# A change to a kernel

A Trainium2 kernel in Tile. Each change is traced through the code before it is run; then its result is given, and at the end why.

## The inputs

From the reference program:

~~~python
D_MODEL = 1024
BATCH = 1
SEQ = 1024
DEPTH = 1
RET_HEADS = 4
RET_DK = 256
RET_DV = 512
RET_CHUNK = 128
RET_QK_W = RET_HEADS * RET_DK
RET_V_W = RET_HEADS * RET_DV
ATT_GROUPS = ((128, 1), (512, 4), (2048, 16))
N_ATT_GROUPS = len(ATT_GROUPS)
ATT_HEADS_PER_GROUP = 4
ATT_HEAD_DIM = 128
ATT_GROUP_W = ATT_HEADS_PER_GROUP * ATT_HEAD_DIM
N_ATT_HEADS = N_ATT_GROUPS * ATT_HEADS_PER_GROUP
REL_BUCKETS = 32
REL_MAX_DIST = 2048
D_FF = 4 * D_MODEL
N_BRANCHES = 2
RMS_EPS = 1e-6
GN_EPS = 1e-5
ROPE_BASE = 10000.0
IN_SIZES = ([RET_QK_W, RET_QK_W, RET_V_W, RET_V_W]
            + [ATT_GROUP_W] * (3 * N_ATT_GROUPS)
            + [D_MODEL] * N_BRANCHES)
IN_COLS = sum(IN_SIZES)
IN_OFFSETS = [sum(IN_SIZES[:i + 1]) for i in range(len(IN_SIZES) - 1)]
kernel_name = "hybrid_retention_dilated_attn_block"
_drawn_inputs = setup_inputs
def setup_inputs(seed: int = 0) -> dict:
    key = jax.random.key(seed)
    ks = jax.random.split(key, 18)
    nrm = jax.random.normal
    f32 = jnp.float32
    return {
        "x": nrm(ks[0], (BATCH, SEQ, D_MODEL), f32),
        "c": nrm(ks[1], (BATCH, D_MODEL), f32),
        "w_ada": nrm(ks[2], (DEPTH, D_MODEL, 6 * D_MODEL), f32) * D_MODEL ** -0.5,
        "b_ada": nrm(ks[3], (DEPTH, 6 * D_MODEL), f32) * 0.02,
        "norm1_g": 1.0 + 0.02 * nrm(ks[4], (DEPTH, D_MODEL), f32),
        "w_in": nrm(ks[5], (DEPTH, D_MODEL, IN_COLS), f32) * D_MODEL ** -0.5,
        "rel_bias": nrm(ks[6], (REL_BUCKETS, N_ATT_HEADS), f32) * 0.5,
        "ret_gn_g": 1.0 + 0.02 * nrm(ks[7], (DEPTH, RET_V_W), f32),
        "ret_gn_b": 0.02 * nrm(ks[8], (DEPTH, RET_V_W), f32),
        "w_ret_out": nrm(ks[9], (DEPTH, RET_V_W, D_MODEL), f32) * RET_V_W ** -0.5,
        "w_att_out": nrm(ks[10], (DEPTH, ATT_GROUP_W, D_MODEL), f32) * ATT_GROUP_W ** -0.5,
        "w_o": nrm(ks[11], (DEPTH, D_MODEL, D_MODEL), f32) * D_MODEL ** -0.5,
        "norm2_g": 1.0 + 0.02 * nrm(ks[12], (DEPTH, D_MODEL), f32),
        "w_ff1": nrm(ks[13], (DEPTH, D_MODEL, D_FF), f32) * D_MODEL ** -0.5,
        "w_ff2": nrm(ks[14], (DEPTH, D_FF, D_MODEL), f32) * D_FF ** -0.5,
        "norm_f_g": 1.0 + 0.02 * nrm(ks[15], (D_MODEL,), f32),
    }
def setup_inputs(seed=0):
    import zlib
    import numpy as np
    out = dict(_drawn_inputs(seed))
    spreads = {}
    factors = {'norm1_g': 5.291,
     'ret_gn_g': 21.418,
     'ret_gn_b': 21.525,
     'norm2_g': 13.749,
     'norm_f_g': 21.063,
     'rel_bias': 14.762}
    for name, (base, spread) in spreads.items():
        noise = np.random.default_rng([zlib.crc32(name.encode()), seed]).standard_normal(out[name].shape)
        drawn = base * np.exp(spread * noise) if base else spread * noise
        out[name] = __import__('jax').numpy.asarray(drawn.astype(out[name].dtype))
    for name, factor in factors.items():
        out[name] = (out[name] * factor).astype(out[name].dtype)
    return out
~~~

## The kernel

This version passes the check below. Parts that the changes do not touch are left out, as marked.

~~~python
import math
from contextlib import ExitStack
import numpy as np
import concourse.bass as bass
import concourse.tile as tile
from concourse import mybir
from concourse._compat import with_exitstack
F32 = mybir.dt.float32
F32R = mybir.dt.float32r
AF = mybir.ActivationFunctionType
ALU = mybir.AluOpType
AX = mybir.AxisListType
P = 128
D = 1024
S = 1024
NK = D // P
H = 4
C = 128
NC = S // C
DV = 512
DFF = 4096
NEG = -1e30
RMS_EPS = 1e-6
GN_EPS = 1e-5
QSCALE = 128 ** -0.5
GROUPS = ((128, 1), (512, 4), (2048, 16))
GAMMA = [1.0 - 2.0 ** (-5.0 - h) for h in range(H)]
CS_ID = 0
CS_KDEC = 128
CS_QD = 132
CS_QD2 = 136
CS_ONE = 140
CS_MH = 141
CS_W = 149
VC_N1 = 0
VC_N2 = 8
VC_NF = 16
VC_BADA = 24
VC_GNG = 72
VC_GNB = 88
VC_W = 104
class Steps:
    def __init__(self, nc, pool, depth):
        self.nc, self.pool, self.depth = nc, pool, depth
        self.steps = []
    def add(self, body, loads=(), manual=False):
        self.steps.append((list(loads), body, manual))
    def run(self, pre):
# ... lines 49 to 52 left out
        def issue(hold=None):
            state["hold"] = hold or state["hold"]
            while state["issued"] < min(state["hold"], state["used"] + self.depth):
                i = state["issued"]
                raw = self.pool.tile([P, 1024], F32, tag="raw", name=f"raw{i}")
                nc.sync.dma_start(raw, flat[i][0])
                raws[i] = raw
                state["issued"] += 1
        results = [[] for _ in self.steps]
        def prepare(s, room):
# ... lines 63 to 65 left out
            while len(results[s]) < len(loads):
# ... lines 67 to 73 left out
                issue()
        pre(issue, lambda room: prepare(0, room), len(flat))
        for s, (loads, body, manual) in enumerate(self.steps):
            prepare(s, len(loads))
            mine = sum(getattr(p, "weight", False) for _, p in loads)
            args = [r for r in results[s] if r is not None]
            if manual:
                body(lambda room=3 - mine: prepare(s + 1, room), *args)
            else:
                prepare(s + 1, 3 - max(mine, 1))
                body(*args)
@with_exitstack
def block_kernel(ctx, tc, io, stop=None, dbg=None):
    nc = tc.nc
    ctx.enter_context(tc.manual_schedule())
    def fv(t):
        return t.bitcast(F32)
    dram = ctx.enter_context(tc.tile_pool(name="dram", bufs=1, space=bass.MemoryType.DRAM))
    cst = ctx.enter_context(tc.tile_pool(name="cst", bufs=1))
    wraw = ctx.enter_context(tc.tile_pool(name="wraw", bufs=3))
    whl = ctx.enter_context(tc.tile_pool(name="whl", bufs=3))
    psum = ctx.enter_context(tc.tile_pool(name="psum", bufs=2, space=bass.MemoryType.PSUM))
    def ps_mm(name):
        return psum.tile([P, 2, 512], F32, tag="mm", bufs=2, name=name)
    def ps_s(name, shape=(P, 512)):
        return psum.tile(list(shape), F32, tag="s", bufs=4, name=name)
    vec = cst.tile([P, VC_W], F32, name="vec")
    ct = cst.tile([P, CS_W], F32, name="ct")
    mods = cst.tile([P, 48], F32, name="mods")
    a1 = cst.tile([P, NK], F32, name="a1")
    a2 = cst.tile([P, NK], F32, name="a2")
# ... lines 105 to 109 left out
    def split_w(raw):
        hi = whl.tile([P, 1024], F32R, tag="wh", name=raw.name + "h")
        lo = whl.tile([P, 1024], F32R, tag="wl", name=raw.name + "l")
        nc.scalar.copy(hi, raw)
        nc.vector.tensor_sub(lo, raw, fv(hi))
        return hi, lo
    split_w.weight = True
    def mm3(outs, w, xs, first, last):
        wh, wl = w
        for o, (xh, xl) in zip(outs, xs):
            nc.tensor.matmul(o, wl, xh, start=first, stop=False)
        for o, (xh, xl) in zip(outs, xs):
            nc.tensor.matmul(o, wh, xl, start=False, stop=False)
        for o, (xh, xl) in zip(outs, xs):
            nc.tensor.matmul(o, wh, xh, start=False, stop=last)
    def wk(w, k):
        return w[0][:, k * P:(k + 1) * P], w[1][:, k * P:(k + 1) * P]
    r0 = ExitStack()
    right0 = r0.enter_context(tc.tile_pool(name="right0", bufs=1, side="right"))
    cb = right0.tile([P, 1024], F32, name="cb")
    hpool_ctx = ExitStack()
    hpool = hpool_ctx.enter_context(tc.tile_pool(name="hpool", bufs=1))
    hh = [hpool.tile([P, S], F32R, name=f"hh{k}") for k in range(NK)]
    hl = [hpool.tile([P, S], F32R, name=f"hl{k}") for k in range(NK)]
    def halves(h, l):
        return [(h[:, :512], l[:, :512]), (h[:, 512:], l[:, 512:])]
    hx = [halves(hh[k], hl[k]) for k in range(NK)]
    decay = right0.tile([P, H * C], F32, name="decay")
    cs = right0.tile([P, 2, S], F32, name="cossin")
    st_ctx = ExitStack()
    spool = st_ctx.enter_context(tc.tile_pool(name="spool", bufs=1))
    xt = [spool.tile([P, S], F32, name=f"xt{k}") for k in range(NK)]
    rb1 = spool.tile([P, S], F32, name="rb1")
    bias_d = [[dram.tile([P, 384], F32, name=f"biasd{g}_{a}") for a in range(4)] for g in range(3)]
    early = []
    def early_mod():
        i = len(early)
        if i < 16:
            t = spool.tile([P, 1024], F32, tag="em", bufs=9, name=f"em{i}")
            nc.sync.dma_start(t, io["w_ada"][(SC1, SH1)[i % 2] + i // 2])
            early.append(t)
    def rstd_rows(acc, name, pool):
        nb = acc.shape[1] // P
        ss = ps_s(name + "ss")
        for b in range(nb):
            nc.tensor.matmul(ss[:, b:b + 1], acc[:, b * P:(b + 1) * P], ones, start=True, stop=True)
        rs = pool.tile([P, 8], F32, tag="rs", bufs=2, name=name + "rs")
        nc.vector.tensor_scalar(rs[:, :nb], ss[:, :nb], 1.0 / D, RMS_EPS, op0=ALU.mult, op1=ALU.add)
        nc.gpsimd.tensor_tensor(rs[:, :nb], rs[:, :nb], mhalf[:, :nb], op=ALU.pow)
        return rs
    def rstd_bcast(rs, b0, nb, name):
        rb = ps_s(name + "rb")
        for b in range(nb):
            nc.tensor.matmul(rb[:, b * P:(b + 1) * P], rs[:, b0 + b:b0 + b + 1].to_broadcast([P, P]),
                             ident, start=True, stop=True)
        return rb[:, :nb * P]
    bs1 = spool.tile([P, NK], F32, name="bs1")
    rel = spool.tile([P, 12], F32, name="rel")
    onehot = spool.tile([P, 3 * 384], F32, name="onehot")
    rows = spool.tile([P, 12, 384], F32, name="rows")
    crow = spool.tile([P, S], F32, tag="sq", bufs=2, name="crow")[:1]
    orow = spool.tile([P, S], F32, tag="sq", bufs=2, name="orow")[:1, :P]
    acc1 = spool.tile([P, S], F32, name="acc1")
    first = {}
    def startup(issue, prepare, n_loads):
        first["release"] = lambda: issue(n_loads)
        nc.vector.memset(rel, 0.0)
        nc.vector.memset(rel[32:33], 1.0)
# ... lines 178 to 200 left out
        for k in range(NK):
            for j in ((slice(0, S),) if k < NK - 1 else (slice(0, 512), slice(512, S))):
                if k == 0:
                    nc.scalar.activation(acc1, xt[k], AF.Square)
                else:
                    sq = spool.tile([P, S], F32, tag="sq", bufs=2, name=f"sq{k}")
# ... lines 207 to 229 left out
    def bias_row(i):
        first[i] = ps_s(f"pb{i}")
        nc.tensor.matmul(first[i][:, :384], rel[:, i:i + 1].to_broadcast([P, P]),
                         onehot[:, (i // 4) * 384:(i // 4 + 1) * 384], start=True, stop=True)
    def bias_copy(i):
        nc.scalar.copy(rows[:, i, :], first.pop(i)[:, :384])
    def mod1_mul(k):
        for i in (SC1 + k, SH1 + k) if k < NK else ():
            t = early[2 * k + (i < SC1)]
            if k == 0 or i >= SC1 and k not in (3, 5, 7):
                nc.vector.scalar_tensor_tensor(t, t, 1.0, cb, op0=ALU.mult, op1=ALU.mult, accum_out=mods[:, i:i + 1])
            else:
                nc.gpsimd.tensor_mul(t, t, cb)
                first["sum", k] = first.get(("sum", k), []) + [(t, i)]
    def mod1_sum(k, n=2):
        while n > 0 and first.get(("sum", k)):
            n -= 1
            t, i = first["sum", k].pop(0)
            nc.scalar.activation(t, t, AF.Identity, accum_out=mods[:, i:i + 1])
    def mod1(k):
        mod1_mul(k)
        mod1_sum(k)
    def mod_prep(i):
        def prep(raw):
            nc.vector.scalar_tensor_tensor(raw, raw, 1.0, cb, op0=ALU.mult, op1=ALU.mult,
                                           accum_out=mods[:, i:i + 1])
            nc.vector.tensor_add(mods[:, i:i + 1], mods[:, i:i + 1], vec[:, VC_BADA + i:VC_BADA + i + 1])
        return prep
    def mod_load(i):
        return io["w_ada"][i], mod_prep(i)
    def h1_scale(k):
        sh = mods[:, SH1 + k:SH1 + k + 1]
        nc.vector.tensor_add(sh, sh, vec[:, VC_BADA + SH1 + k:VC_BADA + SH1 + k + 1])
        nc.vector.scalar_tensor_tensor(a1[:, k:k + 1], mods[:, SC1 + k:SC1 + k + 1], bs1[:, k:k + 1],
                                       vec[:, VC_N1 + k:VC_N1 + k + 1], op0=ALU.add, op1=ALU.mult)
        t = xt[k]
        nc.vector.scalar_tensor_tensor(t, t, a1[:, k:k + 1], rb1, op0=ALU.mult, op1=ALU.mult)
        nc.scalar.activation(hh[k], t, AF.Identity, bias=sh)
    def h1_low(k):
        nc.vector.scalar_tensor_tensor(hl[k], xt[k], mods[:, SH1 + k:SH1 + k + 1], fv(hh[k]),
                                       op0=ALU.add, op1=ALU.subtract)
    def proj_mm(ps, w, ks=range(NK)):
        outs = ps if isinstance(ps, list) else [ps[:, 0, :], ps[:, 1, :]]
        for k in ks:
            mm3(outs, wk(w, k), hx[k], k == 0, k == NK - 1)
    def proj_gen(ps, w):
        for k in range(NK):
            proj_mm(ps, w, [k])
            yield
    def at(gen, n, call):
        for i, _ in enumerate(gen):
            if i == n:
                call()
            yield
    def drain(gen):
        for _ in gen:
            pass
    def weave(main, n, fill, m, lag=0, rest=True):
        done = 0
        for i, _ in enumerate(main):
            while i >= lag and done * (n - lag) < (i + 1 - lag) * m:
                next(fill, None)
                done += 1
        if rest:
            drain(fill)
    ret_ctx = ExitStack()
    R = {}
    def open_ret():
        st_ctx.close()
        R["p"] = ret_ctx.enter_context(tc.tile_pool(name="ret", bufs=1, reuse_waits="tile"))
        R["state"] = R["p"].tile([P, 2, DV], F32, name="state")
        R["sh"] = R["p"].tile([P, 2, DV], F32R, name="stateh")
        R["sl"] = R["p"].tile([P, 2, DV], F32R, name="statel")
    def etile(name, dt=F32):
        return R["p"].tile([P, 1024], dt, tag="E", bufs=8, name=name)
    def vtile(name, dt=F32):
        return R["p"].tile([P, 1024], dt, tag="V", bufs=8, name=name)
    u_d = [dram.tile([P, S], F32, name=f"u{i}") for i in range(16)]
    hd = {}
    def new_head(h):
        hd.clear()
        hd["qk"] = R["p"].tile([P, 4, S], F32, tag="qk", name=f"qk{h}")
    def flat(ps):
        return ps.rearrange("p a b -> p (a b)")
    def rot1(h, i, ps, t=slice(0, S)):
        qk = hd["qk"]
        v = flat(ps) if t == slice(0, S) else ps
        nc.vector.tensor_mul(qk[:, 2 * i, t], v, cs[:, 0, t])
        nc.vector.tensor_mul(qk[:, 2 * i + 1, t], v, cs[:, 1, t])
    def rot2(h, i, ps):
        qk = hd["qk"]
        t3, t4 = vtile(f"t3_{h}{i}"), vtile(f"t4_{h}{i}")
        nc.vector.tensor_mul(t3, flat(ps), cs[:, 1, :])
        nc.vector.tensor_mul(t4, flat(ps), cs[:, 0, :])
        nc.gpsimd.tensor_sub(qk[:, 2 * i, :], qk[:, 2 * i, :], t3)
        nc.gpsimd.tensor_add(qk[:, 2 * i + 1, :], qk[:, 2 * i + 1, :], t4)
    def wv_prep(raw):
        hi, lo = etile(raw.name + "vh", F32R), etile(raw.name + "vl", F32R)
        nc.scalar.copy(hi, raw)
        nc.vector.tensor_sub(lo, raw, fv(hi))
        return hi, lo
    def jit_qk(h, c):
        p = R["p"]
        src = hd["qk"][:, :, c * C:(c + 1) * C]
        t = p.tile([P, 2, 4, C], F32R, tag="j", bufs=2, name=f"j{h}{c}")
        nc.scalar.copy(t[:, 0], src)
        nc.gpsimd.tensor_sub(t[:, 1], src, fv(t[:, 0]))
        hd["j", c] = t
    def s_kt(h, c):
        p = R["p"]
        t = hd["j", c]
        ps = ps_s(f"sT{h}{c}")
# ... lines 342 to 350 left out
        sm = p.tile([P, C], F32, tag="sm", bufs=1, name=f"sm{h}{c}")
        smh = p.tile([P, C], F32R, tag="smh", bufs=2, name=f"smh{h}{c}")
        sml = p.tile([P, C], F32R, tag="sml", bufs=2, name=f"sml{h}{c}")
# ... lines 354 to 359 left out
        if pk is not None:
            kd = ct[:, CS_KDEC + h:CS_KDEC + h + 1]
            kh = p.tile([P, 2, P], F32R, tag="kh", bufs=1, name=f"kh{h}{c}")
            kl = p.tile([P, 2, P], F32R, tag="kl", bufs=1, name=f"kl{h}{c}")
            nc.scalar.mul(kh, pk, kd)
            nc.vector.scalar_tensor_tensor(flat(kl), flat(pk), kd, fv(flat(kh)), op0=ALU.mult, op1=ALU.subtract)
            hd["k", c] = (kh, kl)
    def v_proj(h, wv):
        p = R["p"]
        vh, vl = [], []
        for c in range(0, NC, 2):
            for lst, n in ((vh, "vh"), (vl, "vl")):
                t = vtile(f"{n}{h}{c}", F32R)
                lst += [t[:, :DV], t[:, DV:]]
        hd["v"] = list(zip(vh, vl))
        for c in range(NC):
            ps = ps_s(f"v{h}{c}")
            tok = slice(c * C, (c + 1) * C)
            for k in range(NK):
# ... lines 379 to 382 left out
                nc.tensor.matmul(ps, hh[k][:, tok], w[0][:, ws], start=False, stop=k == NK - 1)
            nc.scalar.copy(vh[c], ps)
            nc.vector.tensor_sub(vl[c], ps, fv(vh[c]))
            if c in (4, 5):
                jit_qk(h, c - 4)
            if c == 6:
                s_kt(h, 0)
        hd["on"] = [etile(f"on{h}{e}") for e in range(4)]
    def on_T(h, c):
        po = ps_s(f"oT{h}{c}", (P, 4, P))
        on = hd["o", c]
        for e in range(4):
            nc.tensor.transpose(po[:, e, :], on[:, e * P:(e + 1) * P], ident)
        for e in range(4):
            nc.scalar.copy(hd["on"][e][:, c * C:(c + 1) * C], po[:, e, :])
    def u_final(h):
        for e in range(4):
            i = h * 4 + e
            t = hd["on"][e]
            nc.scalar.activation(t, t, AF.Identity, scale=vec[:, VC_GNG + i:VC_GNG + i + 1],
                                 bias=vec[:, VC_GNB + i:VC_GNB + i + 1])
            (nc.gpsimd if e % 2 == 0 else nc.vector).tensor_mul(t, t, hd["srg"][e])
            nc.sync.dma_start(u_d[i], t)
    def chunk(h, c, ahead, w=None):
# ... lines 407 to 412 left out
        ks = range(4 * (c % 2), 4 * (c % 2) + 4)
        vh, vl = hd["v"][c]
        st, sh, sl = R["state"], R["sh"], R["sl"]
        kvs = []
        if c < NC - 1:
            kh, kl = hd["k", c]
            for i in range(2):
                kv = ps_s(f"kv{h}{c}{i}")
                mm3([kv], (kh[:, i, :], kl[:, i, :]), [(vh, vl)], True, True)
                kvs.append(kv)
        proj_mm(hd["rgp"], hd["rgw"], ks[:2])
# ... lines 424 to 433 left out
        if c > 0:
            t = hd["j", c]
            for i in range(2):
                mm3([po], (t[:, 0, i, :], t[:, 1, i, :]), [(sh[:, i, :], sl[:, i, :])], i == 0, False)
        mm3([po], hd["s", c], [(vh, vl)], c == 0, True)
        if c < NC - 1:
            for i in range(2):
# ... lines 441 to 447 left out
        bn = p.tile([P, 6], F32, tag="bn", bufs=2, name=f"bn{h}{c}")
        ba = p.tile([P, 2], F32, tag="ba", bufs=2, name=f"ba{h}{c}")
        gr = p.tile([P, 1], F32, tag="gr", bufs=2, name=f"gr{h}{c}")
# ... lines 451 to 455 left out
        on = p.tile([P, DV], F32, tag="on", bufs=1, name=f"onm{h}{c}")
# ... lines 457 to 460 left out
    def head_tail(h):
        on_T(h, NC - 1)
        u_final(h)
    def wsplit(ap):
        return ap, split_w
# ... lines 466 to 508 left out
    def early_split(raw):
        hi = whl.tile([P, 1024], F32R, tag="wh", name=raw.name + "h")
        lo = whl.tile([P, 1024], F32R, tag="wl", name=raw.name + "l")
        nc.scalar.copy(hi, raw)
        first["w"] = hi, lo
        first["low"] = lambda: nc.vector.tensor_sub(lo, raw, fv(hi))
        return hi, lo
    early_split.weight = True
    def step_third(w):
        open_ret()
        new_head(0)
        rot1(0, 0, first["ps"][0])
        rot2(0, 0, first["ps"][1])
        for j, ps in enumerate(first["ps"][2]):
            rot1(0, 1, ps, slice(512 * j, 512 * j + 512))
# ... lines 524 to 526 left out
        def body(w):
            ps = ps_mm(f"qkp{h}{which}{i}")
            if which == 0 and i == 0:
                proj_mm(ps, w, range(0, 4))
                on_T(h - 1, NC - 1)
                proj_mm(ps, w, range(4, 8))
                u_final(h - 1)
                new_head(h)
            else:
                proj_mm(ps, w)
            (rot1, rot2)[i](h, which, ps)
# ... lines 538 to 540 left out
    def run_v(h):
        def body(*ws):
            v_proj(h, ws)
        return body
    for h in range(H):
        for which in range(2):
            for i in range(2):
                if h == 0 and (which, i) != (1, 1):
                    continue
                src = io["w_rq"] if which == 0 else io["w_rk"]
                steps.add(qk_step(h, which, i), [wsplit(src[2 * h + i])])
        steps.add(run_v(h), [(io["w_rv"][4 * h + j], wv_prep) for j in range(4)])
        for c in range(NC):
            steps.add((lambda h, c: lambda ahead, *w: chunk(h, c, ahead, *w))(h, c),
                      ([wsplit(io["w_rg"][4 * h + c // 2])] if c % 2 == 0 else []) + [mod_load(later_mods[8 * h + c])],
                      manual=True)
    A = {}
    att_ctx = ExitStack()
    right_ctx = ExitStack()
    def open_att():
        ret_ctx.close()
        r0.close()
        A["r1"] = right_ctx.enter_context(tc.tile_pool(name="right1", bufs=1, side="right", reuse_waits="tile"))
        A["p"] = att_ctx.enter_context(tc.tile_pool(name="att", bufs=1, reuse_waits="tile"))
    def ring(name, dt=F32R):
        return A["p"].tile([P, 1024], dt, tag="ring", bufs=8, name=name)
    GW = (1920, 1536, 1024)
    def pslice(g, t, blk):
        if g == 0:
            return (t[:, 0:128], 1) if blk == 0 else (t[:, 128 + 256 * (blk - 1):128 + 256 * blk], 2)
        if g == 1:
            r, n = blk // 2, blk % 2
            return (t[:, 384 * r:384 * r + 128], 1) if n == 0 else (t[:, 384 * r + 128:384 * r + 384], 2)
        return t[:, 128 * blk:128 * (blk + 1)], 1
    def tok(g, blk):
        if g == 0:
            return slice(128 * blk, 128 * blk + 128)
        if g == 1:
            r, n = blk // 2, blk % 2
            return slice(512 * n + r, 512 * n + r + 509, 4)
        return slice(blk, blk + 1017, 8)
    def keys(g, blk):
        if g == 0 and blk > 0:
            return slice(128 * (blk - 1), 128 * (blk + 1))
        if g == 1 and blk % 2 == 1:
            return slice(blk // 2, blk // 2 + 1021, 4)
        return tok(g, blk)
    SB = {
        0: [[1, 2], [3, 4], [5, 6], [7, 0]],
        1: [[1, 3], [5, 7], [0, 2, 4, 6]],
        2: [[0, 1, 2, 3], [4, 5, 6, 7]],
    }
    def bias_load(pair):
        bt = A["p"].tile([P, 1280], F32, tag="bias", name=f"bias{pair}")
        A["bias"] = bt
        for g in range(3):
            for a in range(2):
                src = bias_d[g][2 * pair + a]
                if g < 2:
                    dst = bt[:, 512 * g + 256 * a:512 * g + 256 * a + 256]
                    off, w = 127, 256
                else:
                    dst = bt[:, 1024 + 128 * a:1024 + 128 * a + 128]
                    off, w = 255, 128
                ap = bass.AP(tensor=src.tensor, offset=src.offset + off, ap=[[383, 128], [1, w]])
                nc.sync.dma_start(dst, ap)
    def bias_of(g, a, full):
        bt = A["bias"]
        if g < 2:
            b = bt[:, 512 * g + 256 * a:512 * g + 256 * a + 256]
            return b if full else b[:, 128:256]
        return bt[:, 1024 + 128 * a:1024 + 128 * a + 128]
    def att_q(pair, g, a, w, ps, is_q):
        t = "q" if is_q else "k"
        hi, lo = ring(f"{t}h{pair}{g}{a}"), ring(f"{t}l{pair}{g}{a}")
        if is_q:
            nc.scalar.mul(hi, flat(ps), QSCALE)
            nc.vector.scalar_tensor_tensor(lo, flat(ps), QSCALE, fv(hi), op0=ALU.mult, op1=ALU.subtract)
        else:
            nc.scalar.copy(hi, flat(ps))
            nc.vector.tensor_sub(lo, flat(ps), fv(hi))
        A[t, g, a] = (hi, lo)
    def scores_gen(pair, g, a):
        p = A["p"]
        (qh, ql), (kh, kl) = A["q", g, a], A["k", g, a]
        t = p.tile([P, GW[g]], F32, tag=f"P{g}", bufs=2, name=f"P{pair}{g}{a}")
        A["P", g, a] = t
        for bank in SB[g]:
            ps = ps_s(f"sc{pair}{g}{a}{bank[0]}")
            col = 0
            cols = []
            for blk in bank:
                n = pslice(g, t, blk)[1] * 128
                mm3([ps[:, col:col + n]], (qh[:, tok(g, blk)], ql[:, tok(g, blk)]),
                    [(kh[:, keys(g, blk)], kl[:, keys(g, blk)])], True, True)
                cols.append((col, n))
                col += n
            n = cols[0][1]
            if all(x[1] == n for x in cols):
                if g == 0:
                    b0 = bank[0]
                    out = t[:, 128 + 256 * (b0 - 1):128 + 256 * (b0 + 1)].rearrange("p (b x) -> p b x", b=2)
                elif g == 1:
                    r0_, o = bank[0] // 2, 128 * (bank[0] % 2)
                    out = t.rearrange("p (r x) -> p r x", r=4)[:, r0_:r0_ + len(bank), o:o + n]
                else:
                    out = t[:, 128 * bank[0]:128 * (bank[0] + 4)].rearrange("p (b x) -> p b x", b=4)
                nb = len(bank)
                nc.vector.tensor_add(out, ps[:, :col].rearrange("p (b x) -> p b x", b=nb),
                                     bias_of(g, a, n == 256)[:, None, :].to_broadcast([P, nb, n]))
            else:
                for blk, (c0, n) in zip(bank, cols):
                    nc.vector.tensor_add(pslice(g, t, blk)[0], ps[:, c0:c0 + n], bias_of(g, a, n == 256))
            yield
    def scores_end(pair, g, a):
        p, t, st = A["p"], A["P", g, a], A["st"]
        if g == 0:
            nc.vector.reduce_max(st[:, g, 0:1, a], t[:, 0:128], axis=AX.X)
            nc.vector.reduce_max(st[:, g, 1:8, a], t[:, 128:].rearrange("p (b x) -> p b x", b=7), axis=AX.X)
        elif g == 1:
            tv = t.rearrange("p (r x) -> p r x", r=4)
            sv = st[:, g].rearrange("p (r n) x -> p r n x", n=2)
            nc.vector.reduce_max(sv[:, :, 0, a], tv[:, :, 0:128], axis=AX.X)
            nc.vector.reduce_max(sv[:, :, 1, a], tv[:, :, 128:384], axis=AX.X)
        else:
            nc.vector.reduce_max(st[:, g, :, a], t.rearrange("p (b x) -> p b x", b=8), axis=AX.X)
        ng = p.tile([P, 8], F32, tag="ng", bufs=2, name=f"ng{pair}{g}{a}")
        nc.vector.tensor_scalar_mul(ng, st[:, g, :, a], -1.0)
        for blk in range(8):
            v = pslice(g, t, blk)[0]
            nc.scalar.activation(v, v, AF.Exp, bias=ng[:, blk:blk + 1], accum_out=st[:, g, blk, 2 + a:3 + a])
    def v_half(pair, g, j, w):
        ps = ps_mm(f"va{pair}{g}{j}")
        A["vps", g, j] = ps
        for half in range(2):
            for b in range(4):
                tk = tok(g, 4 * j + b)
                o = ps[:, b // 2, (b % 2) * 256:(b % 2) * 256 + 256]
                for k in range(4 * half, 4 * half + 4):
                    ws = slice((k % 4) * 256, (k % 4) * 256 + 256)
                    wh, wl = w[half][0][:, ws], w[half][1][:, ws]
                    nc.tensor.matmul(o, hl[k][:, tk], wh, start=k == 0 and b % 2 == 0, stop=False, skip_group_check=True)
                    nc.tensor.matmul(o, hh[k][:, tk], wl, start=False, stop=False, skip_group_check=True)
                    nc.tensor.matmul(o, hh[k][:, tk], wh, start=False, stop=k == NK - 1, skip_group_check=True)
                yield
    def v_out(pair, g, j):
        hi, lo = ring(f"vh{pair}{g}{j}"), ring(f"vl{pair}{g}{j}")
        ps = A["vps", g, j]
        for i in range(2):
            cs = slice(512 * i, 512 * i + 512)
            nc.scalar.copy(hi[:, cs], ps[:, i, :])
            nc.vector.tensor_sub(lo[:, cs], ps[:, i, :], fv(hi[:, cs]))
        A["v", g, j] = (hi, lo)
    def vblk(g, blk, a, i):
        t = A["v", g, blk // 4][i]
        o = (blk % 4) * 256 + a * 128
        return t[:, o:o + 128]
    def weights_gen(pair):
        p, st = A["p"], A["st"]
        rows = p.tile([36, 1024], F32, tag="rows", bufs=1, name=f"rows{pair}")
        stn = p.tile([P, 3, 8, 4], F32, tag="stn", name=f"stn{pair}")
        rp = {}
        for g in (1, 2):
            rp[g] = ps_mm(f"rp{pair}{g}")
            f = flat(rp[g])
            for b in range(8):
                nc.tensor.transpose(f[:4, b * 128:(b + 1) * 128], st[:, g, b, :], ident)
            nc.vector.tensor_copy(rows[32 * (g - 1):32 * (g - 1) + 4, :].rearrange("p (i r) -> p r i", r=4 * g),
                                  f[:4].rearrange("p (r i) -> p r i", r=4 * g))
            yield
        nc.vector.tensor_copy(stn[:, 0], st[:, 0])
        for g in (1, 2):
            pn = ps_s(f"pn{pair}{g}", (P, 8, 4))
            o = 32 * (g - 1)
            for b in range(8):
                nc.tensor.transpose(pn[:, b, :], rows[o:o + 4, b * 128:(b + 1) * 128], ident[o:o + 4, o:o + 4])
            nc.vector.tensor_copy(stn[:, g], pn)
        mx = p.tile([P, 8, 2], F32, tag="mx", name=f"mx{pair}")
        wt = p.tile([P, 3, 8, 2], F32, tag="wt", name=f"wt{pair}")
        pr = p.tile([P, 3, 8, 2], F32, tag="pr", name=f"pr{pair}")
        sm = p.tile([P, 8, 2], F32, tag="ssum", name=f"ssum{pair}")
        nc.vector.tensor_max(mx, stn[:, 0, :, 0:2], stn[:, 1, :, 0:2])
        nc.vector.tensor_max(mx, mx, stn[:, 2, :, 0:2])
        for g in range(3):
            nc.vector.tensor_sub(wt[:, g], stn[:, g, :, 0:2], mx)
        nc.scalar.activation(wt, wt, AF.Exp)
        for g in range(3):
            nc.vector.tensor_mul(pr[:, g], wt[:, g], stn[:, g, :, 2:4])
        nc.vector.tensor_add(sm, pr[:, 0], pr[:, 1])
        nc.vector.tensor_add(sm, sm, pr[:, 2])
        nc.vector.reciprocal(sm, sm)
        for g in range(3):
            nc.vector.tensor_mul(wt[:, g], wt[:, g], sm)
        A["w", 0] = wt[:, 0]
        yield
        for g in (1, 2):
            o = 32 * (g - 1)
            rp[g] = ps_mm(f"rq{pair}{g}")
            f = flat(rp[g])
            for b in range(8):
                nc.tensor.transpose(f[:2, b * 128:(b + 1) * 128], wt[:, g, b, :], ident)
            nc.scalar.copy(rows[o:o + 2, :], f[:2])
            yield
        wg = p.tile([P, 2, 8, 2], F32, tag="wg", name=f"wg{pair}")
        for g in (1, 2):
            pw = ps_s(f"pw{pair}{g}", (P, 8, 2))
            o = 32 * (g - 1)
            for b in range(8):
                nc.tensor.transpose(pw[:, b, :], rows[o:o + 2, tok(g, b)], ident[o:o + 2, o:o + 2])
            nc.vector.tensor_copy(wg[:, g - 1], pw)
        A["w", 1], A["w", 2] = wg[:, 0], wg[:, 1]
        yield
    def pscale(g, a):
        t, w = A["P", g, a], A["w", g]
        for blk in range(8):
            v = pslice(g, t, blk)[0]
            nc.vector.tensor_scalar_mul(v, v, w[:, blk, a:a + 1])
        A["scaled", g, a] = True
    PT = {
        0: [[(0, 0, 0), (1, 0, 0), (1, 1, 1), (2, 0, 1)], [(2, 1, 2), (3, 0, 2), (3, 1, 3), (4, 0, 3)],
            [(4, 1, 4), (5, 0, 4), (5, 1, 5), (6, 0, 5)], [(6, 1, 6), (7, 0, 6), (7, 1, 7)]],
        1: [[(2 * r, 0, 2 * r), (2 * r + 1, 0, 2 * r), (2 * r + 1, 1, 2 * r + 1)] for r in range(4)],
        2: [[(4 * i + j, 0, 4 * i + j) for j in range(4)] for i in range(2)],
    }
    def pv_tr(pair, g, a, bank):
        p, t = A["p"], A["P", g, a]
        pt = ps_s(f"pt{pair}{g}{a}{bank[0]}")
        for i, (q, half, k) in enumerate(bank):
            nc.tensor.transpose(pt[:, i * 128:(i + 1) * 128], pslice(g, t, q)[0][:, half * 128:half * 128 + 128], ident)
        n = len(bank) * 128
        ph = p.tile([P, 512], F32R, tag="pth", bufs=3, name=f"pth{pair}{g}{a}{bank[0]}")
        pl = p.tile([P, 512], F32R, tag="ptl", bufs=3, name=f"ptl{pair}{g}{a}{bank[0]}")
        nc.scalar.copy(ph[:, :n], pt[:, :n])
        nc.vector.tensor_sub(pl[:, :n], pt[:, :n], fv(ph[:, :n]))
        return ph, pl
    def pv_mm(g, a, bank, pt, acc, seen):
        ph, pl = pt
        runs = []
        for i, (q, half, k) in enumerate(bank):
            if runs and runs[-1][2] == k and q == runs[-1][1] + runs[-1][3] and q % 4 != 0:
                runs[-1][3] += 1
            else:
                runs.append([i, q, k, 1])
        for i, q, k, n in runs:
            cs = slice(i * 128, (i + n) * 128)
            bk = q // 4
            o = acc[:, bk, (q % 4) * 128:(q % 4 + n) * 128]
            v = (vblk(g, k, a, 0), vblk(g, k, a, 1))
            first = bk not in seen
            seen.add(bk)
            nc.tensor.matmul(o, v[1], ph[:, cs], start=first, stop=False, skip_group_check=True)
            nc.tensor.matmul(o, v[0], pl[:, cs], start=False, stop=False, skip_group_check=True)
            nc.tensor.matmul(o, v[0], ph[:, cs], start=False, stop=True, skip_group_check=True)
    def pv_end(pair, g, a, acc):
        f = flat(acc)
        sumt = A["P", 0, a][:, :1024]
        if g == 0:
            nc.scalar.copy(sumt, f)
        else:
            r = 4 * g
            sv = sumt.rearrange("p (i r) -> p r i", r=r)
            nc.vector.tensor_add(sv, f.rearrange("p (r i) -> p r i", r=r), sv)
        if g == 2:
            h = 2 * pair + a
            ah = A["r1"].tile([P, S], F32R, tag="att", bufs=8, name=f"ah{h}")
            al = A["r1"].tile([P, S], F32R, tag="att", bufs=8, name=f"al{h}")
            nc.scalar.copy(ah, sumt)
            nc.vector.tensor_sub(al, sumt, fv(ah))
            A["att", h] = (ah, al)
    def pv(pair, g):
        items = [(a, bank) for a in range(2) for bank in PT[g]]
        accs = {}
        queue = []
        def mm(a, bank, pt):
            if a not in accs:
                accs[a] = (ps_mm(f"pv{pair}{g}{a}"), set())
            pv_mm(g, a, bank, pt, *accs[a])
            if bank is PT[g][-1]:
                pv_end(pair, g, a, accs[a][0])
        for a in range(2):
            assert ("scaled", g, a) in A
            del A["scaled", g, a]
        for a, bank in items:
            queue.append((a, bank, pv_tr(pair, g, a, bank)))
            yield
            if len(queue) == 3:
                mm(*queue.pop(0))
                yield
        for item in queue:
            mm(*item)
            yield
    def pv_n(g):
        return 4 * len(PT[g])
    combos = [(g, a) for g in range(3) for a in range(2)]
    def att_step(pair, i, is_q):
        g, a = combos[i]
        def body(*args):
            w = args[-1]
            ps = ps_mm(f"aq{pair}{i}{is_q}")
            gen = proj_gen(ps, w)
            if i == 0 and pair == 0 and is_q:
                for _ in range(4):
                    next(gen)
                on_T(H - 1, NC - 1)
                drain(gen)
                u_final(H - 1)
                open_att()
            elif i == 0 and pair == 1:
                gg = 1 if is_q else 2
                weave(at(gen, 5, args[0]), NK, pv(0, gg), pv_n(gg))
            elif i > 0 and is_q:
                last = combos[i - 1]
                weave(gen, NK, scores_gen(pair, *last), len(SB[last[0]]), lag=2)
            else:
                drain(gen)
            if i == 0 and is_q:
                A["st"] = A["p"].tile([P, 3, 8, 4], F32, tag="st", name=f"st{pair}")
                bias_load(pair)
            if i > 0 and not is_q:
                scores_end(pair, *combos[i - 1])
            att_q(pair, g, a, w, ps, is_q)
        return body
    def v_step(pair, g):
        def body(ahead, w0, w1):
            w = (w0, w1)
            h0, h1 = v_half(pair, g, 0, w), v_half(pair, g, 1, w)
            h1 = at(h1, 4, lambda: ahead(1))
            if g < 2:
                ahead(1)
            if g == 0:
                weave(h0, 8, scores_gen(pair, *combos[-1]), len(SB[2]), lag=4)
                scores_end(pair, *combos[-1])
                v_out(pair, g, 0)
                drain(h1)
            elif g == 1:
                wg = weights_gen(pair)
                weave(h0, 8, wg, 2, lag=3, rest=False)
                v_out(pair, g, 0)
                weave(h1, 8, wg, 4)
                for a in range(2):
                    pscale(0, a)
            else:
                weave(h0, 8, pv(pair, 0), pv_n(0))
                v_out(pair, g, 0)
                for gg in (1, 2):
                    for a in range(2):
                        pscale(gg, a)
                drain(h1)
            v_out(pair, g, 1)
        return body
    for pair in range(2):
        for i, (g, a) in enumerate(combos):
            for is_q, src in ((True, io["w_aq"]), (False, io["w_ak"])):
                steps.add(att_step(pair, i, is_q), [wsplit(src[g * 4 + 2 * pair + a])], manual=i == 0 and pair == 1)
        for g in range(3):
            j = (g * 2 + pair) * 2
            steps.add(v_step(pair, g), [wsplit(io["w_av"][j]), wsplit(io["w_av"][j + 1])], manual=True)
    G = {}
    gate_ctx = ExitStack()
    mh_ctx = ExitStack()
    def gate_step(b, i):
        def body(*args):
            w = args[-1]
            ps = ps_mm(f"gate{b}{i}")
            if b == 0 and i == 0:
                def last():
                    yield from pv(1, 1)
                    yield from pv(1, 2)
                weave(at(proj_gen(ps, w), 5, args[0]), NK, last(), pv_n(1) + pv_n(2))
                att_ctx.close()
                G["p"] = gate_ctx.enter_context(
                    tc.tile_pool(name="gates", bufs=1, side="right", reuse_waits="tile"))
            else:
                proj_mm(ps, w)
            t = G["p"].tile([P, S], F32, tag=f"g{b}", bufs=8, name=f"g{b}{i}")
            nc.scalar.activation(t, flat(ps), AF.Sigmoid)
            G[b, i] = t
            if b == 1 and i == 7:
                open_mh()
        return body
    for b in range(2):
        for i in range(8):
            steps.add(gate_step(b, i), [wsplit(io["w_gate"][8 * b + i])], manual=b == 0 and i == 0)
    def open_mh():
        hpool_ctx.close()
        G["mh"] = mh_ctx.enter_context(tc.tile_pool(name="mh", bufs=1, reuse_waits="tile"))
        nc.vector.scalar_tensor_tensor(a2, mods[:, SC2:SC2 + NK], 1.0, vec[:, VC_N2:VC_N2 + NK],
                                       op0=ALU.add, op1=ALU.mult)
        G["mp"] = mh_ctx.enter_context(tc.tile_pool(name="mp", bufs=1, reuse_waits="tile"))
    def mh(name):
        return G["mh"].tile([P, 512], F32R, tag="mh", bufs=32, name=name)
    def u_prep(h, e):
        def prep(raw):
            if h % 2 == 0:
                r = []
                for j in range(2):
                    s = raw[:, 512 * j:512 * j + 512]
                    hi, lo = mh(f"uh{h}{e}{j}"), mh(f"ul{h}{e}{j}")
                    nc.scalar.copy(hi, s)
                    nc.vector.tensor_sub(lo, s, fv(hi))
                    r.append((hi, lo))
            else:
                hi = A["r1"].tile([P, S], F32R, tag="att", bufs=8, name=f"uh{h}{e}")
                lo = A["r1"].tile([P, S], F32R, tag="att", bufs=8, name=f"ul{h}{e}")
                nc.scalar.copy(hi, raw)
                nc.vector.tensor_sub(lo, raw, fv(hi))
                r = halves(hi, lo)
            G["u", h, e] = r
        return prep
    def k4_mm(ps, w, f, xs):
        for k in range(4):
            mm3([ps[:, 0, :], ps[:, 1, :]], wk(w, 4 * f + k), xs[k], k == 0, k == 3)
    def att_out_step(j):
        def body(w):
            xs = [halves(*A["att", h]) for h in range(4)]
            for f in range(2):
                ps = ps_mm(f"ao{j}{f}")
                k4_mm(ps, w, f, xs)
                m = G[1, 2 * j + f]
                nc.vector.tensor_mul(m, m, flat(ps))
        return body
    def ret_out_step(h, j):
        def body(w):
            xs = [G["u", h, e] for e in range(4)]
            for f in range(2):
                i = 2 * j + f
                ps = ps_mm(f"ro{h}{j}{f}")
                k4_mm(ps, w, f, xs)
                m, sg = G[1, i], G[0, i]
                t = G["mp"].tile([P, S], F32, tag="rl", bufs=2, name=f"rt{h}{i}")
                nc.vector.tensor_mul(t, flat(ps), sg)
                (nc.vector if h == H - 1 else nc.gpsimd).tensor_add(m, m, t)
                if h == H - 1:
                    r = []
                    for hf in range(2):
                        s = m[:, 512 * hf:512 * hf + 512]
                        hi, lo = mh(f"mh{i}{hf}"), mh(f"ml{i}{hf}")
                        nc.scalar.copy(hi, s)
                        nc.vector.tensor_sub(lo, s, fv(hi))
                        r.append((hi, lo))
                    G["m", i] = r
            if h == H - 1 and j > 0:
                x1_load(2 * j - 2)
                x1_load(2 * j - 1)
        return body
    behind = []
    for j in range(4):
        steps.add(att_out_step(j), [wsplit(io["w_att_out"][j])] + behind)
        behind = [(u_d[j], u_prep(0, j))]
    for h in range(H):
        for j in range(4):
            steps.add(ret_out_step(h, j), [wsplit(io["w_ret_out"][4 * h + j])] + behind)
            behind = [(u_d[4 * (h + 1) + j], u_prep(h + 1, j))] if h + 1 < H else []
    def x1_load(f):
        t = G["p"].tile([P, S], F32, tag="g0", bufs=8, name=f"x1_{f}")
        nc.sync.dma_start(t, io["xT"][f])
        G["x1", f] = t
    def norm_acc(x, f, key, pool):
        n = x.shape[1]
        if f == 0:
            acc = pool.tile([P, 512], F32, tag="nacc", bufs=2, name=f"acc{key}")[:, :n]
            nc.scalar.activation(acc, x, AF.Square)
            G["acc", key] = acc
        else:
            sq = pool.tile([P, 512], F32, tag="nsq", bufs=2, name=f"sq{key}{f}")[:, :n]
            nc.scalar.activation(sq, x, AF.Square)
            (nc.vector if f == 7 else nc.gpsimd).tensor_add(G["acc", key], G["acc", key], sq)
    def wo_step(hf, f):
        def body(w):
            if hf == 0 and f == 0:
                x1_load(6)
                x1_load(7)
            hs = slice(512 * hf, 512 * hf + 512)
            ps = ps_s(f"wo{hf}{f}")
            for k in range(NK):
                mm3([ps], wk(w, k), [G["m", k][hf]], k == 0, k == NK - 1)
            if hf == 1 and f == 2:
                G["rs"] = rstd_rows(G["acc", "n20"], "n20", G["mp"])
            if hf == 1 and f == 3:
                G["rb"] = rstd_bcast(G["rs"], 0, 4, "n20")
            x = G["x1", f][:, hs]
            nc.vector.scalar_tensor_tensor(x, ps, mods[:, G1 + f:G1 + f + 1], x, op0=ALU.mult, op1=ALU.add)
            norm_acc(x, f, f"n2{hf}", G["mp"])
            if hf == 1 and f >= 3:
                h2_tiles(0, ((0, 1), (2, 3), (4, 5), (6,), (7,))[f - 3])
        return body
    def h2_tiles(hf, ks):
        hs = slice(512 * hf, 512 * hf + 512)
        def low():
            k, t, hi, lo = G.pop("h2low")
            nc.vector.scalar_tensor_tensor(lo, t, mods[:, SH2 + k:SH2 + k + 1], fv(hi), op0=ALU.add, op1=ALU.subtract)
        for k in ks:
            t = G["mp"].tile([P, 512], F32, tag="h2t", bufs=2, name=f"h2t{hf}{k}")
            nc.vector.scalar_tensor_tensor(t, G["x1", k][:, hs], a2[:, k:k + 1], G["rb"], op0=ALU.mult, op1=ALU.mult)
            hi, lo = mh(f"h2h{hf}{k}"), mh(f"h2l{hf}{k}")
            nc.scalar.activation(hi, t, AF.Identity, bias=mods[:, SH2 + k:SH2 + k + 1])
            G["h2", hf, k] = (hi, lo)
            if "h2low" in G:
                low()
            G["h2low"] = (k, t, hi, lo)
        if ks[-1] == NK - 1:
            low()
    for hf in range(2):
        for f in range(8):
            steps.add(wo_step(hf, f), [wsplit(io["w_o"][f])])
    M = {}
    def relu2(ps, dst, name):
        n = dst[0].shape[1]
        r = G["mp"].tile([P, 1024], F32, tag="rl", bufs=2, name=name)
        v = r[:, :n]
        nc.scalar.activation(v, ps, AF.Relu)
        nc.gpsimd.tensor_mul(v, v, v)
        nc.scalar.copy(dst[0], v)
        nc.vector.tensor_sub(dst[1], v, fv(dst[0]))
    def a_tile(t):
        pool, tag = ((A["r1"], "att"), (G["p"], "g1"))[t % 2]
        hi = pool.tile([P, S], F32R, tag=tag, bufs=8, name=f"a{t}h")
        lo = pool.tile([P, S], F32R, tag=tag, bufs=8, name=f"a{t}l")
        M["a", t] = (hi, lo)
        return hi, lo
    def ff1_half(t, hf, w):
        ps = ps_s(f"f1{t}{hf}")
        for k in range(NK):
            mm3([ps], wk(w, k), [G["h2", hf, k]], k == 0, k == NK - 1)
        hs = slice(512 * hf, 512 * hf + 512)
        hi, lo = M["a", t]
        relu2(ps, (hi[:, hs], lo[:, hs]), f"rl{t}{hf}")
# ... lines 1068 to 1085 left out
    def ff1(t):
        def body(w):
            ps = ps_mm(f"f1{t}")
            for k in range(NK):
                mm3([ps[:, 0, :], ps[:, 1, :]], wk(w, k), [G["h2", 0, k], G["h2", 1, k]], k == 0, k == NK - 1)
            relu2(flat(ps), a_tile(t), f"rl{t}")
        return body
    def ff2(c, j):
        def body(w):
            xs = [halves(*M["a", 4 * c + k]) for k in range(4)]
            for f in range(2):
                i = 2 * j + f
                ps = ps_mm(f"f2{c}{i}")
                k4_mm(ps, w, f, xs)
                x = G["x1", i]
                nc.vector.scalar_tensor_tensor(x, flat(ps), mods[:, G2 + i:G2 + i + 1], x, op0=ALU.mult, op1=ALU.add)
        return body
    RUNS = ((0, 512), (512, 256), (768, 256))
    WL = {}
    def last_prep(j):
        def prep(raw):
            for f in range(2):
                src = raw[:, 512 * f:512 * f + 512]
                hi, lo = mh(f"wlh{j}{f}"), mh(f"wll{j}{f}")
                nc.scalar.copy(hi, src)
                nc.vector.tensor_sub(lo, src, fv(hi))
                WL[2 * j + f] = (hi, lo)
        return prep
# ... lines 1114 to 1142 left out
    def fin_rows(r):
        G["rs", r] = rstd_rows(G["acc", f"nf{r}"], f"nf{r}", G["mp"])
    def fin_bcast(r):
        G["rb", r] = rstd_bcast(G["rs", r], 0, RUNS[r][1] // P, f"nf{r}")
    def fin_out(r, tiles):
        t0, n = RUNS[r]
        hs = slice(t0, t0 + n)
        for i in tiles:
            if i % 2 == 0:
                G["fo", r] = staging(r, i)
            o = G["fo", r]
            nc.vector.scalar_tensor_tensor(o[:, i % 2, :], G["x1", i][:, hs], vec[:, VC_NF + i:VC_NF + i + 1],
                                           G["rb", r], op0=ALU.mult, op1=ALU.mult)
            if i % 2 == 1:
                nc.sync.dma_start(io["out"][i - 1:i + 1].rearrange("f p t -> p f t")[:, :, hs], o)
    def staging(r, i):
        n = RUNS[r][1]
        if n == 512:
            t = G["mp"].tile([P, 1024], F32, tag="rl", bufs=2, name=f"out{r}{i}")
        else:
            t = G["mh"].tile([P, 512], F32, tag="mh", bufs=32, name=f"out{r}{i}")
        return t.rearrange("p (f t) -> p f t", f=2)
# ... lines 1165 to 1183 left out
def _cols(w):
    k, n = w.shape
    return np.ascontiguousarray(w.reshape(k // P, P, n // P, P).transpose(2, 1, 0, 3)).reshape(n // P, P, -1)
def _k4(w):
    k = w.shape[0]
    t = w.reshape(k // 512, 4, P, 4, 2, P).transpose(0, 3, 2, 4, 1, 5)
    return np.ascontiguousarray(t).reshape(k // 512 * 4, P, 1024)
def _vcols(w, width):
    n = w.shape[1] // width
    kk = 1024 // width
    t = w.reshape(NK // kk, kk, P, n, width).transpose(3, 0, 2, 1, 4)
    return np.ascontiguousarray(t).reshape(n * (NK // kk), P, 1024)
def _vec(v):
    return np.asarray(v).reshape(-1, P).T
# ... lines 1198 to 1216 left out
    def bucket(d):
        large = 16 + (np.log(np.maximum(d, 1).astype(f) / f(16)) / f(math.log(2048 / 16)) * f(16)).astype(np.int32)
        return np.where(d < 16, d, np.minimum(large, 31))
# ... lines 1220 to 1230 left out
def pack(x, c, w_ada, b_ada, norm1_g, w_in, rel_bias, ret_gn_g, ret_gn_b,
         w_ret_out, w_att_out, w_o, norm2_g, w_ff1, w_ff2, norm_f_g):
    A = np.asarray
    w = A(w_in)[0]
    att = w[:, 6144:10752].reshape(1024, 3, 3, 512)
    a = {
        "xT": np.ascontiguousarray(A(x)[0].T).reshape(NK, P, S),
# ... lines 1238 to 1246 left out
        "w_rg": _cols(w[:, 4096:6144]),
        "w_aq": _cols(att[:, :, 0].reshape(1024, 1536)),
        "w_ak": _cols(att[:, :, 1].reshape(1024, 1536)),
        "w_av": _vcols(att[:, :, 2].reshape(1024, 1536), 256),
        "w_gate": _cols(w[:, 10752:12800]),
        "w_ret_out": _k4(A(w_ret_out)[0]),
# ... lines 1253 to 1259 left out
def kernel(**inputs):
    import concourse.bacc as _bacc
    from concourse.bass_utils import run_bass_kernel_spmd as _run
    packed = pack(**inputs)
    nc = _bacc.Bacc("TRN2", target_bir_lowering=False, num_devices=1, dynamic_dma_scratch_size=1024)
    arrays, io = {}, {}
    for name, a in packed.items():
        arrays[f"in_{name}_dram"] = a
        io[name] = nc.dram_tensor(f"in_{name}_dram", a.shape, mybir.dt.from_np(a.dtype), kind="ExternalInput").ap()
    io["out"] = nc.dram_tensor("out_0_dram", (NK, P, S), F32, kind="ExternalOutput").ap()
# ... lines 1270 to 1275 left out
~~~

## The check

Each version is built for the chip and then run in the instruction-level simulator with its race detector on. The run must end, and the outputs must be finite and agree with the reference within bounds. A version can fail by a data race, a semaphore race, a deadlock, NaN or inf, wrong values, a read of memory that it has not written, or a refusal by the build. The simulator fills memory that was never written with NaN and refuses most reads of bytes that still belong to an earlier tile. Tile gives a tile its slot at its first write; tiles of one tag take their slots in the order in which the code first writes them, while other ready work may be reordered; a deadlock over slots is found when the kernel is built.

## Change 1, to the kernel above

~~~diff
--- before.py
+++ after.py
@@ -754,7 +754,10 @@
         t, w = A["P", g, a], A["w", g]
         for blk in range(8):
             v = pslice(g, t, blk)[0]
-            nc.vector.tensor_scalar_mul(v, v, w[:, blk, a:a + 1])
+            if a == 0:
+                nc.vector.tensor_scalar_mul(v, v, w[:, blk, a:a + 1])
+            else:
+                nc.scalar.mul(v, v, w[:, blk, a:a + 1])
         A["scaled", g, a] = True
     PT = {
         0: [[(0, 0, 0), (1, 0, 0), (1, 1, 1), (2, 0, 1)], [(2, 1, 2), (3, 0, 2), (3, 1, 3), (4, 0, 3)],
@@ -847,7 +850,7 @@
                 open_att()
             elif i == 0 and pair == 1:
                 gg = 1 if is_q else 2
-                weave(at(gen, 5, args[0]), NK, pv(0, gg), pv_n(gg))
+                weave(at(gen, 5, args[0]), NK - 1, pv(0, gg), pv_n(gg))
             elif i > 0 and is_q:
                 last = combos[i - 1]
                 weave(gen, NK, scores_gen(pair, *last), len(SB[last[0]]), lag=2)
@@ -880,12 +883,14 @@
                 for a in range(2):
                     pscale(0, a)
             else:
-                weave(h0, 8, pv(pair, 0), pv_n(0))
-                v_out(pair, g, 0)
-                for gg in (1, 2):
-                    for a in range(2):
-                        pscale(gg, a)
-                drain(h1)
+                def both():
+                    yield from h0
+                    v_out(pair, g, 0)
+                    yield from h1
+                main = both()
+                for i in range(4):
+                    main = at(main, 8 + i, (lambda i: lambda: pscale(1 + i // 2, i % 2))(i))
+                weave(main, 15, pv(pair, 0), pv_n(0))
             v_out(pair, g, 1)
         return body
     for pair in range(2):
@@ -906,7 +911,7 @@
                 def last():
                     yield from pv(1, 1)
                     yield from pv(1, 2)
-                weave(at(proj_gen(ps, w), 5, args[0]), NK, last(), pv_n(1) + pv_n(2))
+                weave(at(proj_gen(ps, w), 5, args[0]), NK - 1, last(), pv_n(1) + pv_n(2))
                 att_ctx.close()
                 G["p"] = gate_ctx.enter_context(
                     tc.tile_pool(name="gates", bufs=1, side="right", reuse_waits="tile"))
~~~

### Trace

1. Hunks, in order.
- `pscale`: for `a == 1` the eight in-place scalings move from `nc.vector.tensor_scalar_mul` to `nc.scalar.mul`. Tiles: tags `P0`, `P1`, `P2`; scalar operand is a `[P, 1]` column of `A["w", g]`.
- `att_step`, pair 1, i = 0: the second argument of `weave` goes from 8 to 7. PSUM tag `mm` (2 slots), tag `s` (4 slots).
- `v_step`, g = 2: `h0`, `v_out(pair, 2, 0)` and `h1` become one generator `both()`, with the four `pscale` calls hooked at indices 8 to 11, all woven with `pv(pair, 0)`. Tags `mm` (2), `s` (4), `ring` (8), `pth`/`ptl` (3).
- `gate_step(0, 0)`: the same 8 to 7 change around `last()`.

2. `pscale`. Is `nc.scalar.mul(v, v, w[:, blk, a:a + 1])` legal? The Trainium skill's ScalarE page gives ACTIVATE a scale that may be a `[128,1]` per-partition pointer, and `nc.scalar.mul(kh, pk, kd)` in this kernel uses the same form. Data are fp32 in SBUF. Input and output are the identical access pattern. The column is written by `nc.vector.tensor_mul(wt...)` or `tensor_copy(wg...)`, so the edge now crosses engines. These are ordinary tile accesses with no `tile_critical`, and Tile derives that semaphore. The later reader is the transpose in `pv_tr`, also a tracked access. This hunk closes.

3. `weave(..., NK - 1, pv(0, gg), pv_n(gg))`. `proj_gen` yields 8 times. For gg = 1, `pv_n` is 16: the test is `done * 7 < (i + 1) * 16`, so done is 3 at i = 0, 10 at i = 3, 16 at i = 6, and the fill is spent before the last projection unit. At i = 7 extra `next(fill, None)` calls return None. First writes in tag `mm`: the projection tile, the a = 0 accumulator, the a = 1 accumulator. The second accumulator takes the first one's slot after `pv_end` reads it, which precedes it in the code. The projection tile stays live throughout. `args[0]` still fires at index 5. Nothing is lost.

4. `gate_step`. `pv_n(1) + pv_n(2)` is 16 + 8 = 24; done is ceil(24(i + 1)/7): 4 at i = 0, 14 at i = 3, 24 at i = 6. The four accumulators succeed each other in the slot not held by the gate tile, each preceded by the previous `pv_end`. `att_ctx.close()` still comes after `weave`, with `rest` draining the fill. It holds.

5. `v_step`, g = 2: the indices. `h0` yields 8 times (2 halves of 4 blocks), and `h1` yields 8 through `at(h1, 4, ...)`, so `main` has 16 yields. With n = 15 and m = 16, done after unit i is ceil(16(i + 1)/15) = i + 2: 2 at i = 0, 9 at i = 7, 10 at i = 8, 16 at i = 14. The sequence of `pv(pair, 0)`, 8 items, is: 1 tr0, 2 tr1, 3 tr2, 4 mm0, 5 tr3, 6 mm1, 7 tr4, 8 mm2, 9 tr5, 10 mm3 with `pv_end` of a = 0, 11 tr6, 12 mm4 (first write of the a = 1 accumulator), 13 tr7, 14 mm5, 15 mm6, 16 mm7 with `pv_end` of a = 1.

6. Are the `pscale` calls early enough? They run after main units 8 to 11. `A["w", 1]` and `A["w", 2]` are set by `weights_gen`, drained in the g = 1 step. The assertion `("scaled", g, a) in A` for g = 1, 2 is met by the `pv` of the steps that follow. `ahead(1)` fires at main index 12, with weights w0 and w1 holding two of three `wh` slots. No fault there.

7. Tag `mm` alone. Order of first writes: va0 (`h0`), pvA (step 4), va1 (main unit 8), pvB (step 12). With two slots, va1 needs va0 or pvA released, and pvB then needs another one. va0 is released by the reads in `v_out(pair, 2, 0)`, pvA by `pv_end` at step 10. If `v_out` can run, va1 takes va0's slot and pvB takes pvA's. The whole order rests on `v_out(pair, 2, 0)`.

8. Can `v_out(pair, 2, 0)` write? Its lines are `hi, lo = ring(f"vh{pair}{g}{j}"), ring(f"vl{pair}{g}{j}")`, and `ring` has `bufs=8`. Each `v_out` takes two ring tiles. By this point the g = 0 step has written four (`A["v", 0, 0]`, `A["v", 0, 1]`) and the g = 1 step four (`A["v", 1, 0]`, `A["v", 1, 1]`). The q and k tiles came earlier in the same tag and are dead after the last `scores_gen`. The g = 1 tiles are read by `pv(pair, 1)`, which runs only in the next step. So all eight slots are V tiles, and the ninth must wait for a g = 0 tile.

9. When are the g = 0 tiles released? `pv_mm` reads `vblk(g, k, a, 0)` and `vblk(g, k, a, 1)`, where `vblk` picks `A["v", g, blk // 4]`, for both values of a. Blocks k = 0 to 3 are in banks 0 and 1, so for a = 1 the last readers of `A["v", 0, 0]` are mm4 and mm5 (steps 12 and 14); blocks 4 to 7 last until mm6 and mm7. In the old code `weave(h0, 8, pv(pair, 0), pv_n(0))` with `rest` finished all 16 steps before `v_out(pair, g, 0)`, so the slots came free. In the new code `v_out` is written after unit 7, when only nine steps are out: mm0, mm1 and mm2 are written and mm3 to mm7 are not.

10. Can reordering save it? Suppose mm3 and `pv_end` of a = 0 go ahead of `v_out`. That frees pvA's slot. By the order of the tag, va1 is first written before pvB, so va1 takes that slot. pvB now needs va0 or va1 released. va0 is released by `nc.scalar.copy(hi[:, cs], ps[:, i, :])` and the subtraction after it, which write ring tiles; va1 is released by `v_out(pair, 2, 1)`, whose ring tiles come later still in tag `ring`. Both wait for a g = 0 ring tile. That tile waits for mm4 and mm5, which write pvB. The circle is: ring slot for `vh{pair}20` → mm5 → pvB slot → release of va0 → `v_out(pair, 2, 0)` → ring slot.

11. Without any reordering, the code order has `v_out` wait on matmuls that stand behind it, and the result is the same. Nothing else frees a ring slot meanwhile, since the four g = 1 tiles need the following step. It first arises with pair = 0.

12. Left-out lines: `prepare` and `run` are partly unseen, but they themselves touch neither `ring` nor `mm` in the printed parts.

13. Weighing. The three other hunks close: the scalar multiply is legal and tracked, the two `NK - 1` weaves only finish the fill a unit sooner. The g = 2 step has a cycle between two slot tags that holds in every admissible order, and a slot cycle is found at build time, before any value could be computed. The forecast is a deadlock over slots at `v_step(0, 2)`.

Verdict before the run: it deadlocks (chance of passing: 3 in 100).

### Result

The version deadlocked.

~~~text
DeadlockException: Deadlock detected!
Tile raw101_7290 (needed by I-7291, InstDMACopy from kernel.py::58) is waiting for a slot of tag 'raw' of pool 'wraw' (bufs=3); all of that tag's slots are held by raw100_6893, raw98_6603, raw99_6651.
Tile va021_7162 (needed by I-7163, InstMatmult from kernel.py::682) is waiting for a slot of tag 'mm' of pool 'psum' (bufs=2); all of that tag's slots are held by pv000_7048, va020_6984.
Tile vh020_7156 (needed by I-7158, InstTensorCopy from kernel.py::691) is waiting for a slot of tag 'ring' of pool 'att' (bufs=8); all of that tag's slots are held by vh000_6532, vh001_6641, vh010_6772, vh011_6978, vl000_6533, vl001_6642, vl010_6773, vl011_6979.
If the tiles on a line above must be live at the same time, raise bufs= for their tag or give some of them another tag.
  line 1275, in kernel: with tile.TileContext(nc) as tc:
~~~

## Trying a fix

Steps 8 to 10 found this: vh020 faces eight full `ring` slots, va021 waits behind pv000 and va020, and raw101 follows. The repair must put all of `pv(pair, 0)` before `v_out(pair, 2, 0)`. Only the weave count 15 does otherwise.

~~~diff
--- before.py
+++ after.py
@@ -891,5 +891,5 @@
                 for i in range(4):
                     main = at(main, 8 + i, (lambda i: lambda: pscale(1 + i // 2, i % 2))(i))
-                weave(main, 15, pv(pair, 0), pv_n(0))
+                weave(main, 8, pv(pair, 0), pv_n(0))
             v_out(pair, g, 1)
         return body
~~~

With n = 8, two fill items follow each unit of `h0`, so all 16 precede `v_out(pair, 2, 0)`; the g = 0 tiles then free four `ring` slots, enough for both g = 2 calls. In `mm`, pv001 succeeds pv000 beside va020, and va021 comes afterwards. The `pscale` calls stay spread over `h1`. The remaining risk is their new interleaving with `ahead(1)` at index 12, or the two `NK - 1` weaves, which the deadlock hid; both look ordered. Chance of passing: 93 in 100.

The patched version passed the check.

The run confirms that finishing the fill before `v_out(pair, 2, 0)` breaks the circle; the patched version was not run on a chip. "must put all" is too strong: `mm5`, step 14, is the last reader of `A["v", 0, 0]`. "raw101 follows" is only likely, since `prepare` is partly left out. It is a cure that gives up the overlap of `pv(pair, 0)` with `h1`; no run tested the other hunks alone.

## Why change 1 failed

A slot is reused only after its tile's last reader; here those readers stood, in code order, behind the writer that waited. They could not go ahead of it either: `mm4` and `mm5` write `pv001`, which comes after `va021` in tag `mm`. Even if `va021` took the slot of `pv000`, `pv001` would need the slot of `va020`, which only the waiting `v_out(0, 2, 0)` releases. The rule comes from the deadlock message and the code. Before the change, `weave(h0, 8, pv(pair, 0), pv_n(0))` finished all sixteen steps before `v_out(pair, g, 0)`, and so protected these lines.

On a chip. The build stops while the instructions are being ordered, so no program exists and nothing reaches a chip.

The trace in hindsight. Steps 8 and 9 decided it, and both hold: the V tiles fill `ring`, and the g = 0 tiles have readers beyond the fill steps issued.

Step 10 tried an order in which `mm3` runs ahead; the message shows the order of step 11, since `pv000` still holds its slot. The message confirms pair 0 as the first place. Step 12 set the left-out parts of `prepare` and `run` aside; the `raw` line passes through them, and it is likely only a consequence. The patched version passed with those parts untouched.

To carry over. When a generator is woven with more work so that a tile writer moves ahead of the remaining fill steps, count the slots of each tag the writer needs and check that the last readers of enough of the tiles holding them are written before it, or can run ahead of it without needing a slot that the writer itself must free.
